# A change to a kernel

A Trainium2 kernel in Tile. Each change is traced through the code before it is run; then its result is given, and at the end why.

## The inputs

From the reference program:

~~~python
D_MODEL = 1024
BATCH = 1
SEQ = 128
DEPTH = 1
DEC_BATCH = 1
DEC_SEQ = 1024
PAST_LEN = 128
GRID_W = 64
CHUNK = 128
D_G = 1024
G_HEADS = 8
G_DIM = D_G // G_HEADS
D_RNN = 1024
LRU_HEADS = 16
LRU_DIM = D_RNN // LRU_HEADS
CONV_W = 4
CONV_PAD_L = 2
LRU_C = 8.0
D_FF = 4 * D_MODEL
N_MOD = 6
EPS = 1e-6
SPLITS = [D_G, 2 * D_G, 2 * D_G + D_RNN, 2 * D_G + 2 * D_RNN, 2 * D_G + 2 * D_RNN + D_MODEL]
IN_COLS = 2 * D_G + 2 * D_RNN + 2 * D_MODEL
kernel_name = "hybrid_gmlp_rglru_diffusion_step"
_drawn_inputs = setup_inputs
def setup_inputs(seed: int = 0) -> dict:
    key = jax.random.key(seed)
    ks = jax.random.split(key, 32)
    nrm = lambda k, s, sc: jax.random.normal(k, s, jnp.float32) * sc
    p_lam = jax.random.uniform(ks[20], (DEPTH, 2, D_RNN), jnp.float32, 0.9, 0.999)
    return {
        'x_prompt': nrm(ks[0], (BATCH, SEQ, D_MODEL), 1.0),
        'x_sample': nrm(ks[1], (DEC_BATCH, DEC_SEQ, D_MODEL), 1.0),
        'state_lru': nrm(ks[2], (DEC_BATCH, DEPTH, 2, D_RNN), 0.5),
        'c': nrm(ks[3], (DEC_BATCH, D_MODEL), 1.0),
        'c_ctx': nrm(ks[4], (D_MODEL,), 1.0),
        'w_ada': nrm(ks[5], (DEPTH, D_MODEL, N_MOD * D_MODEL), 0.5 * D_MODEL ** -0.5),
        'b_ada': nrm(ks[6], (DEPTH, N_MOD * D_MODEL), 0.01),
        'g_pre_mix': 1.0 + nrm(ks[7], (DEPTH, D_MODEL), 0.05),
        'g_post_mix': 1.0 + nrm(ks[8], (DEPTH, D_MODEL), 0.05),
        'g_pre_mlp': 1.0 + nrm(ks[9], (DEPTH, D_MODEL), 0.05),
        'g_post_mlp': 1.0 + nrm(ks[10], (DEPTH, D_MODEL), 0.05),
        'w_in': nrm(ks[11], (DEPTH, D_MODEL, IN_COLS), D_MODEL ** -0.5),
        'g_sgu': 1.0 + nrm(ks[12], (DEPTH, D_G), 0.05),
        'w_sp': nrm(ks[13], (DEPTH, G_HEADS, CHUNK, CHUNK), CHUNK ** -0.5),
        'b_sp': 1.0 + nrm(ks[14], (DEPTH, G_HEADS, CHUNK), 0.05),
        'conv_w': nrm(ks[15], (DEPTH, CONV_W, D_RNN), CONV_W ** -0.5),
        'conv_b': nrm(ks[16], (DEPTH, D_RNN), 0.01),
        'w_ra': nrm(ks[17], (DEPTH, 2, LRU_HEADS, LRU_DIM, LRU_DIM), LRU_DIM ** -0.5),
        'b_ra': nrm(ks[18], (DEPTH, 2, D_RNN), 0.1),
        'w_ri': nrm(ks[19], (DEPTH, 2, LRU_HEADS, LRU_DIM, LRU_DIM), LRU_DIM ** -0.5),
        'b_ri': nrm(ks[21], (DEPTH, 2, D_RNN), 0.1),
        'lam': jnp.log(p_lam) - jnp.log1p(-p_lam),
        'w_br_g': nrm(ks[22], (DEPTH, D_G, D_MODEL), D_G ** -0.5),
        'w_br_r': nrm(ks[23], (DEPTH, D_RNN, D_MODEL), D_RNN ** -0.5),
        'w_out': nrm(ks[24], (DEPTH, D_MODEL, D_MODEL), D_MODEL ** -0.5),
        'w_ff1': nrm(ks[25], (DEPTH, D_MODEL, D_FF), D_MODEL ** -0.5),
        'w_ff2': nrm(ks[26], (DEPTH, D_FF, D_MODEL), D_FF ** -0.5),
    }
def setup_inputs(seed=0):
    import zlib
    import numpy as np
    out = dict(_drawn_inputs(seed))
    spreads = {}
    factors = {'state_lru': 7.429,
     'g_post_mix': 4.33,
     'g_pre_mlp': 3.628,
     'g_post_mlp': 4.108,
     'g_sgu': 7.947,
     'b_sp': 8.0,
     'b_ra': 2.868}
    for name, (base, spread) in spreads.items():
        noise = np.random.default_rng([zlib.crc32(name.encode()), seed]).standard_normal(out[name].shape)
        drawn = base * np.exp(spread * noise) if base else spread * noise
        out[name] = __import__('jax').numpy.asarray(drawn.astype(out[name].dtype))
    for name, factor in factors.items():
        out[name] = (out[name] * factor).astype(out[name].dtype)
    return out
~~~

## The kernel

This version passes the check below. Parts that the changes do not touch are left out, as marked.

~~~python
from contextlib import ExitStack
import concourse.bass as bass
import concourse.tile as tile
from concourse import mybir
from concourse._compat import with_exitstack
from concourse.bass_isa import ReduceOp
F32 = mybir.dt.float32
F32R = mybir.dt.float32r
AF = mybir.ActivationFunctionType
ALU = mybir.AluOpType
PSUM = bass.MemoryType.PSUM
P = 128
D = 1024
KT = D // P
NS = 1024
NP = 128
NT = NS + NP
NTT = NT // P
CW = 384
NC3 = NT // CW
SLOTS = 48
V_CW, V_CB, V_BG, V_LAM, V_H0 = 0, 32, 40, 72, 88
V_GPM, V_GSG, V_C, V_GPL, V_BADA = 104, 112, 120, 136, 144
NV = 192
@with_exitstack
def tile_layer(ctx: ExitStack, tc: tile.TileContext, x, vec, rows, bsp, w_spT, ident_in, w_ada1, w_ada, w_in, w_gate,
               w_br_g, w_br_r, w_out, w_ff1, w_ff2, y_p, y_s, st_out):
    nc = tc.nc
    pe, act, dve, pool, sp = nc.tensor, nc.scalar, nc.vector, nc.gpsimd, nc.sync
    ctx.enter_context(tc.manual_schedule())
    cp = ctx.enter_context(tc.tile_pool(name="cp", bufs=1))
    up = ctx.enter_context(tc.tile_pool(name="up", bufs=SLOTS))
    cnt = [0]
    def U(name, dt=F32, shape=(P, NT)):
        cnt[0] += 1
        return up.tile(list(shape), dt, tag="u", name=f"{name}_{cnt[0]}")
    def C(name, shape, dt=F32):
        return cp.tile(list(shape), dt, tag=name, name=name)
    def f32(t):
        return t.bitcast(F32)
    def split(src, name, shape=(P, NT), eng=None):
        hi, lo = U(name + "h", F32R, shape), U(name + "l", F32R, shape)
        act.activation(hi, src, AF.Copy)
        (eng or dve).tensor_tensor(lo, src, f32(hi), op=ALU.subtract)
        return hi, lo
    def chunks(ap):
        return ap.rearrange("p (c n) -> p c n", c=NC3)
    d_mr = [tc.dram_tile([P, NT], F32, name=f"d_mr{j}") for j in range(KT)]
    d_yr = [tc.dram_tile([P, NT], F32, name=f"d_yr{j}") for j in range(KT - 1)]
    d_ta = [tc.dram_tile([P, NT], F32, name=f"d_ta{j}") for j in range(KT)]
    d_tb = [tc.dram_tile([P, NT], F32, name=f"d_tb{j}") for j in range(KT)]
    d_x1 = [tc.dram_tile([P, D], F32, name=f"d_xa{t}") for t in range(NTT)]
    d_mod = [[tc.dram_tile([1, D], F32, name=f"d_mod{m}{v}") for v in range(2)] for m in range(4)]
    V = C("V", [P, NV])
    ident = C("ident", [P, P])
    sp.dma_start(V, vec)
    sp.dma_start(ident, ident_in)
    expo = C("expo", [P, 16])
    pool.memset(expo, -0.5)
    sil = C("sil", [P, KT, 2])
    tmp16 = C("tmp16", [P, KT, 2])
    cv = V[:, V_C:V_C + 16].rearrange("p (v k) -> p k v", v=2)
    act.activation(tmp16, cv, AF.Tanh, scale=0.5)
    dve.scalar_tensor_tensor(sil, tmp16, 1.0, cv, op0=ALU.add, op1=ALU.mult)
    dve.tensor_scalar(sil, sil, 0.5, None, op0=ALU.mult)
    def rsqrt_mean(dst, ss, eps):
        pool.tensor_scalar(ss, ss, 1.0 / D, eps, op0=ALU.mult, op1=ALU.add)
        pool.tensor_tensor(dst, ss, expo[:, :dst.shape[-1]], op=ALU.pow)
    w_in_cols = {"u": 0, "xr": 16, "gr": 24, "ga": 32, "gb": 40}
    stream = []
    for j in range(KT):
        stream += [("xr", j), ("gr", j)] + ([("gb", j - 1)] if j else [])
    stream += [("gb", KT - 1)] + [("ga", j) for j in range(4)]
    stream += [("br", j) for j in range(KT)]
    stream += [("ga", j) for j in range(4, KT)]
    stream += [("u", j) for j in range(KT)]
    stream += [("bg", j) for j in range(KT)]
    stream += [("f1", j) for j in range(32)]
    def wsrc(kind, j):
        if kind in w_in_cols:
            return w_in[w_in_cols[kind] + j]
        return {"br": w_br_r, "bg": w_br_g, "f1": w_ff1}[kind][j]
    wraw, wconv, wopen = {}, {}, {}
    wpos = [0]
    def w_load(i):
        if i < len(stream) and i not in wraw:
            t = U("wr", F32, (P, D))
            sp.dma_start(t, wsrc(*stream[i]))
            wraw[i] = t
    def w_hi(i, eng=None):
        if i < len(stream) and i not in wconv:
            w_load(i)
            raw = wraw.pop(i)
            wraw[i] = None
            hi, lo = U("wh", F32R, (P, D)), U("wl", F32R, (P, D))
            if eng is None:
                act.activation(hi, raw, AF.Copy)
            else:
                eng.tensor_copy(hi, raw)
            wconv[i] = (hi, lo)
            wopen[i] = raw
    def w_lo(i, eng=None):
        if i in wopen:
            hi, lo = wconv[i]
            (eng or dve).tensor_tensor(lo, wopen.pop(i), f32(hi), op=ALU.subtract)
    def w_convert(i):
        w_hi(i)
        w_lo(i)
    def w_next(kind, j, ahead=True, load=True):
        i = wpos[0]
        assert stream[i] == (kind, j), (stream[i], kind, j)
        w_convert(i)
        wpos[0] += 1
        if load:
            w_load(i + 1)
            w_load(i + 2)
        if ahead:
            w_convert(i + 1)
        return wconv.pop(i)
    def kmm(ps, W, X, k, passes, cs=range(NC3)):
        for p in passes:
            w, v = ((W[0], 0), (W[0], 1), (W[1], 0))[p]
            for c in cs:
                pe.matmul(ps(c), w[:, k * P:(k + 1) * P], X[k][v](c), start=k == 0 and p == 0, stop=k == KT - 1 and p == 2)
    def colmm(ps, W, X, cs=range(NC3), ks=range(KT), between=None, at=()):
        n = 0
        for k in ks:
            for p in range(3):
                kmm(ps, W, X, k, (p,), cs)
                n += NC3
                if between is not None and n in at:
                    next(between)
    def acc(t):
        return lambda c: t[:, c * CW:(c + 1) * CW]
# ... lines 135 to 141 left out
    sils = U("sils", F32R, (P, KT, P))
    act.activation(sils, silp, AF.Copy)
    dve.tensor_tensor(tmp16, sil, f32(sils[:, :, 0:2]), op=ALU.subtract)
    act.activation(sils[:, :, 2:4], tmp16, AF.Copy)
    xt, wa = [], {}
    for t in range(NTT):
        xt.append(U("x", F32, (P, D)))
        sp.dma_start(xt[t], x[t * P:(t + 1) * P, :])
    def ada1_load(g):
        for k in range(KT):
            wa[g, k] = U("wa", F32, (P, D))
            sp.dma_start(wa[g, k], w_ada1[g, k])
    ada1_load(0)
    def ada1_split(g, k, eng=None):
        return split(wa.pop((g, k)), "wa", (P, D), eng)
    def ada1_whole(k, pm):
        w = wa.pop((0, k))
        for q in range(2):
            pe.matmul(pm[q], silp[:, k, :], w[:, q * 512:(q + 1) * 512], start=k == 0, stop=False)
    def ada1(k, pm, w):
        for q in range(2):
            for i in range(2):
                pe.matmul(pm[q], sils[:, k, :], w[i][:, q * 512:(q + 1) * 512], start=k == 0 and i == 0,
                          stop=k == KT - 1 and i == 1)
    def ada1_rows(pm):
        mrow = U("mrow", F32, (4, 2, 512))
        dve.tensor_copy(mrow[:, 0, :], pm[0][:4, :])
        act.activation(mrow[:, 1, :], pm[1][:4, :], AF.Copy)
        return mrow
    def ada1_cols(g, mrow, pmt):
        for i in range(8):
            pe.transpose(pmt[:, i * 4:i * 4 + 4], mrow[:, i // 4, i % 4 * P:(i % 4 + 1) * P], ident[:4, :4])
        o = A1B1.rearrange("p (m g k) v -> p m g k v", m=2, g=2)[:, :, g]
        pt = pmt[:, :32].rearrange("p (m k w v) -> p m k w v", m=2, k=4, w=2)
        bias = V[:, V_BADA:V_BADA + 16].rearrange("p (m g k) -> p m g k", m=2, g=2)[:, :, g]
        dve.tensor_tensor(o, pt[:, :, :, 0], bias.unsqueeze(3).to_broadcast([P, 2, 4, 2]), op=ALU.add)
        dve.tensor_tensor(o, o, pt[:, :, :, 1], op=ALU.add)
        gain = V[:, V_GPM + g * 4:V_GPM + g * 4 + 4].unsqueeze(2).to_broadcast([P, 4, 2])
        dve.scalar_tensor_tensor(o[:, 1], o[:, 1], 1.0, gain, op0=ALU.add, op1=ALU.mult)
    spl, e1, s1, s2, q1, sp2, sp4n, states = (
        C(n, [P, 16]) for n in ("spl", "e1", "s1", "s2", "q1", "sp2", "sp4n", "states"))
    hbg = C("hbg", [P, 32])
    def small():
# ... lines 185 to 202 left out
    pq = pqs.enter_context(tc.tile_pool(name="pq", bufs=2, space=PSUM, reuse_waits="tile"))
    def P1(name):
        cnt[0] += 1
        return pq.tile([P, 512], F32, tag="p1", name=f"{name}_{cnt[0]}")
    pm1 = [P1("pm") for q in range(2)]
    def warm_up(n):
        for i in range(n):
            pe.matmul(pm1[0], sils[:, 0, :], sils[:, :4, :].rearrange("p k n -> p (k n)"), start=True, stop=True)
    with tc.tile_pool(name="p0", bufs=2, space=PSUM, reuse_waits="tile") as p0:
        w_load(0)
# ... lines 213 to 215 left out
        def x_norm(t):
            act.activation(junk[:, :D], xt[t], AF.Square, accum_out=ss0[:, t:t + 1])
            rsqrt_mean(r0[:, t:t + 1], ss0[:, t:t + 1], 1e-6)
        def x_scale(t):
            dve.tensor_scalar(xt[t], xt[t], r0[:, t:t + 1], None, op0=ALU.mult)
        pts = {}
        def x_transpose(c, ks):
            for k in ks:
                pts[c, k] = p0.tile([P, CW], F32, tag="pt", name=f"pt{c}_{k}", bufs=4)
                for t in range(3):
                    pe.transpose(pts[c, k][:, t * P:(t + 1) * P], xt[3 * c + t][:, k * P:(k + 1) * P], ident)
        def x_evict(c, ks):
            for k in ks:
                o, pt = xT[k][:, c * CW:(c + 1) * CW], pts.pop((c, k))
                if k % 3 == 1:
                    act.activation(o, pt, AF.Copy)
                else:
                    dve.tensor_copy(o, pt)
        pm = [p0.tile([P, 512], F32, tag="pm", name=f"pm{q}", bufs=2) for q in range(2)]
# ... lines 235 to 239 left out
        x_transpose(*parts[0])
        xs = 4
        for i, part in enumerate(parts):
            new = i % 4 < 3 and xs < NTT
            if new:
                x_norm(xs)
            if i in (7, 9):
                ada1_whole((i - 7) // 2, pm)
# ... lines 248 to 250 left out
            if new:
                x_scale(xs)
                xs += 1
            if i in (9, 10):
                was[i - 5] = ada1_split(0, i - 5)
        del xt, junk
        for k in range(2, 4):
            ada1_whole(k, pm)
        for k in range(4, KT):
            if k not in was:
                was[k] = ada1_split(0, k)
            ada1(k, pm, was.pop(k))
        w_hi(0)
        w_lo(0, pool)
        w_hi(1)
        w_lo(1, pool)
        mrow = ada1_rows(pm)
        warm_up(6)
        pmt = p0.tile([P, CW], F32, tag="pt", name="pmt", bufs=4)
        ada1_cols(0, mrow, pmt)
        warm_up(9)
    with tc.tile_pool(name="pa", bufs=2, space=PSUM, reuse_waits="tile") as pa:
        bank3 = [0]
        def P3(name):
            cnt[0] += 1
            bank3[0] ^= 1
            return pa.tile([P, NC3, 512], F32, tag=f"p3{bank3[0]}", name=f"{name}_{cnt[0]}", bufs=1)
        def pc(t):
            return lambda c: t[:, c, :CW]
        hT, X = [], []
        def modulate(k):
            h, hi, lo = xT[k], U("hh", F32R), U("hl", F32R)
            for v, s in ((0, slice(0, NS)), (1, slice(NS, NT))):
                A, B = A1[:, k, v:v + 1], B1[:, k, v:v + 1]
                for c in (slice(0, CW), slice(CW, NS)) if (k, v) == (0, 0) else (s,):
                    act.activation(hi[:, c], h[:, c], AF.Identity, scale=A, bias=B)
                dve.tensor_scalar(h[:, s], h[:, s], A, B, op0=ALU.mult, op1=ALU.add)
            dve.tensor_tensor(lo, h, f32(hi), op=ALU.subtract)
            xT[k] = None
            hT.append((hi, lo))
            X.append((acc(hi), acc(lo)))
        W0, W1 = w_next("xr", 0, ahead=False, load=False), w_next("gr", 0, ahead=False, load=False)
        px, pg = P3("xr"), P3("gr")
        def ada1_step(ks):
            for k in ks:
                ada1(k, pm1, ada1_split(1, k, pool if k % 2 else None))
        both = ((px, W0), (pg, W1))
        modulate(0)
        modulate(1)
        def k_both(k):
            for passes in ((0, 2), (1,)):
                for ps, W in both:
                    kmm(pc(ps), W, X, k, passes)
# ... lines 304 to 306 left out
        modulate(2)
        colmm(pc(px), W0, X, ks=(2,))
        ada1_step((4, 5))
        modulate(3)
        ada1_step((6, 7))
        mrow = ada1_rows(pm1)
        colmm(pc(pg), W1, X, ks=(2,))
        ada1_cols(1, mrow, P1("pmt"))
        w_load(2)
        w_load(3)
        modulate(4)
        colmm(pc(px), W0, X, ks=(3,))
        colmm(pc(pg), W1, X, ks=(3,))
        k_both(4)
        del mrow, silp, sils, pm
        for k in range(5, KT):
            modulate(k)
            colmm(pc(px), W0, X, ks=(k,))
            colmm(pc(pg), W1, X, ks=(k,))
        del W0, W1
        w_convert(2)
        def gate_hi(j):
            raw = U("gwr", F32, (P, 512))
            sp.dma_start(raw, w_gate[j])
            w = U("gw", F32R, (P, 1024))
            pool.tensor_copy(w[:, :512], raw)
            return raw, w
        def gate_lo(raw, w):
            dve.tensor_tensor(w[:, 512:], raw, f32(w[:, :512]), op=ALU.subtract)
            return w
        def col_matmul(kind, j, between=None, at=(), ahead=False):
            W = w_next(kind, j, ahead=ahead)
            ps = P3(kind)
            colmm(pc(ps), W, X, between=between, at=at)
            return ps
        def xr_evict(ps):
            xr = U("xr")
            act.activation(chunks(xr), ps[:, :, :CW], AF.Copy)
            return xr
        def conv(j, xr):
            xc = U("xc")
            w = lambda k: V[:, V_CW + k * 8 + j:V_CW + k * 8 + j + 1]
            dve.tensor_scalar(xc, xr, w(2), V[:, V_CB + j:V_CB + j + 1], op0=ALU.mult, op1=ALU.add)
            for s, e in ((0, NS), (NS, NT)):
                for k, d in ((0, -2), (1, -1), (3, 1)):
                    a, b = max(s, s - d), min(e, e - d)
                    dve.scalar_tensor_tensor(xc[:, a:b], xr[:, a + d:b + d], w(k), xc[:, a:b], op0=ALU.mult, op1=ALU.add)
            return xc
        def gates(j, gw, xs):
            th = []
            def steps():
                for d in range(2):
                    th.extend([U("th"), U("th")])
                    for h in range(2):
                        ps = P3("g")
                        bank3[0] ^= 1
                        i = d * 2 + h
                        for w in range(2):
                            for c in range(NC3):
                                pe.matmul(ps[:, c, :CW], gw[:, w * 512 + i * P:w * 512 + (i + 1) * P], acc(xs[h])(c),
                                          start=w == 0, stop=w == 1)
                        col = (d * KT + j) * 2 + h
                        o = slice(h * 64, h * 64 + 64)
                        for g in range(2):
                            q = slice(g * 64, g * 64 + 64)
                            act.activation(chunks(th[2 * d + (g ^ h)][o, :]), ps[q, :, :CW], AF.Tanh, scale=0.5,
                                           bias=hbg[q, col:col + 1])
                        yield
            return th, steps()
        def head_hi(xc, xs, h):
            o = slice(h * 64, h * 64 + 64)
            act.activation(xs[h][o, :], xc[o, :], AF.Copy)
        def head_lo(xc, xs):
            for h in range(2):
                o, r = slice(h * 64, h * 64 + 64), slice(64 - h * 64, 128 - h * 64)
                dve.tensor_tensor(xs[h][r, :], xc[o, :], f32(xs[h][o, :]), op=ALU.subtract)
        def decay_tanh(j, th, d):
            tp = U("tp")
            c = slice(d * 8 + j, d * 8 + j + 1)
            act.activation(tp, th[2 * d], AF.Tanh, scale=sp2[:, c], bias=sp2[:, c])
            return tp
        def decay_exp(j, th, d):
            c = slice(d * 8 + j, d * 8 + j + 1)
            act.activation(th[2 * d], th[2 * d], AF.Exp, scale=sp4n[:, c], bias=sp4n[:, c])
        def decay(th, tps):
            for d in range(2):
                a = th[2 * d]
                dve.scalar_tensor_tensor(a, a, 1.0, tps[d], op0=ALU.add, op1=ALU.mult)
                dve.tensor_scalar(a, a, -1.0, 1.0, op0=ALU.mult, op1=ALU.add)
        def norm_act(tps):
            ms = [U("m") for d in range(2)]
            for d in range(2):
                act.activation(ms[d], tps[d], AF.Sqrt, scale=0.25)
            return ms
        def scan(j, d, xc, th, m):
            a, thi = th[2 * d], th[2 * d + 1]
            dve.scalar_tensor_tensor(m, m, 2.5e-7, xc, op0=ALU.max, op1=ALU.mult)
            dve.scalar_tensor_tensor(m, thi, 1.0, m, op0=ALU.add, op1=ALU.mult)
            dve.scalar_tensor_tensor(m, a, 1.0, m, op0=ALU.add, op1=ALU.mult)
            for s, e in ((0, NS), (NS, NT)):
                init = V[:, V_H0 + d * 8 + j:V_H0 + d * 8 + j + 1] if s == 0 else 0.0
                o, aa, bb = thi[:, s:e], a[:, s:e], m[:, s:e]
                if d:
                    o, aa, bb = o[:, ::-1], aa[:, ::-1], bb[:, ::-1]
                dve.tensor_tensor_scan(o, aa, bb, init, op0=ALU.mult, op1=ALU.add)
            last = NS if d else NT - 1
            pool.tensor_copy(states[:, d * 8 + j:d * 8 + j + 1], thi[:, last:last + 1])
        def finish(j, th):
            h = th[1]
            dve.tensor_tensor(h, h, th[3], op=ALU.add)
            y = U("yr")
            dve.tensor_tensor(y, h, gg.pop(j), op=ALU.mult)
            if j + 1 < KT:
                sp.dma_start(d_yr[j], y)
            else:
                yr[j] = y
        def gelu(ps):
            gg = U("gg")
            act.activation(chunks(gg), ps[:, :, :CW], AF.Gelu_apprx_tanh)
            return gg
        def gate_tanh(ps, name):
            t = U(name)
            act.activation(chunks(t), ps[:, :, :CW], AF.Tanh, scale=0.5)
            return t
        def gb_tanh(j, ps):
            sp.dma_start(d_tb[j], gate_tanh(ps, "tb"))
        def ga_tanh(j, ps):
            sp.dma_start(d_ta[j], gate_tanh(ps, "ta"))
        yr, yrs = {}, []
        warm = C("warm", [P, 1])
        pool.memset(warm, 0.0)
        gg, xcs = {}, {}
        def yr_load(js):
            for j in js:
                yr[j] = U("yrl")
                sp.dma_start(yr[j], d_yr[j])
        def yr_split(js):
            for j in js:
                yrs.append(split(yr.pop(j), "yr"))
        raw, gw = gate_hi(0)
        w_hi(3)
        w_lo(3)
        small()
        gate_lo(raw, gw)
        xr = xr_evict(px)
        gg[0] = gelu(pg)
        del px, pg
        xc = conv(0, xr)
        xs = [U("xs", F32R), U("xs", F32R)]
        for h in range(2):
            head_hi(xc, xs, h)
        head_lo(xc, xs)
        pgr = prev = steps = late = None
        def inner(steps, j, th, tps, nxt):
            next(steps)
            if nxt:
                head_hi(*nxt, 0)
            yield
            next(steps)
            if nxt:
                head_hi(*nxt, 1)
            yield
            for s in steps:
                yield
        for j in range(KT + 1):
            more = j + 1 < KT
            kx, kg = (("xr", j + 1), ("gr", j + 1)) if more else (("gb", j), ("ga", 0)) if j < KT else (("ga", 1), ("ga", 2))
            px = col_matmul(*kx, between=steps, at=(12, 30))
            if prev:
                xcp, thp, tps = prev
                for d in range(2):
                    tps.append(decay_tanh(j - 1, thp, d))
                for d in range(2):
                    decay_exp(j - 1, thp, d)
            if more:
                xr = xr_evict(px)
                xcn = conv(j + 1, xr)
                del xr
                nxt = xcn, [U("xs", F32R), U("xs", F32R)]
            else:
                if j < KT:
                    gb_tanh(j, px)
                else:
                    ga_tanh(1, px)
                nxt = None
            if prev:
                ms, tpp = norm_act(tps), tps
            act.activation(warm, warm, AF.Gelu_apprx_tanh)
            if j < KT:
                th, steps = gates(j, gw, xs)
                steps = inner(steps, j, th, [], nxt)
                del xs
            else:
                steps = None
            del px
            pgr = col_matmul(*kg, between=steps, at=(30, 54))
            if more:
                gg[j + 1] = gelu(pgr)
                w_convert(wpos[0])
            else:
                ga_tanh(kg[1], pgr)
            del pgr
            if late:
                finish(*late)
                late = None
            if prev:
                decay(thp, tpp)
                scan(j - 1, 0, xcp, thp, ms[0])
                del tpp
            if more:
                raw, gw = gate_hi(j + 1)
                pgb = col_matmul("gb", j)
                gb_tanh(j, pgb)
                del pgb
            i = wpos[0]
            w_hi(i)
            w_lo(i)
            w_hi(i + 1)
            if more:
                gate_lo(raw, gw)
                del raw
                head_lo(*nxt)
            w_lo(i + 1)
            if prev:
                scan(j - 1, 1, xcp, thp, ms[1])
                late = j - 1, thp
                del xcp, thp, ms
            if j == KT - 1:
                yr_load(range(3))
                yr_split(range(3))
            if j < KT:
                prev = xc, th, []
                del th
            if more:
                xc, xs = nxt
            del nxt
        yr_load(range(3, KT - 1))
        finish(*late)
        del xc, prev, gw, xcn, steps, late, tps
        yr_split(range(3, KT - 1))
        ga_tanh(3, col_matmul("ga", 3))
        yr_split((KT - 1,))
        pst = P1("pst")
        pe.transpose(pst[:16, :P], states, ident)
        sto = C("sto", [16, P])
        act.activation(sto, pst[:16, :P], AF.Copy)
        sp.dma_start(st_out, sto)
        rowt = {}
        def ada_load(m, k):
            raw = U("wa", F32, (P, D))
            sp.dma_start(raw, w_ada[k * P:(k + 1) * P, (2 + m) * D:(3 + m) * D])
            return raw
        ada_ready = {}
        ada_sums, ada_rows = [], []
        def ada_row():
            for m, v, t in ada_rows:
                sp.dma_start(d_mod[m][v], t[0:1, :])
            ada_rows.clear()
            if ada_sums:
                m, v, t = ada_sums.pop(0)
                o = U("adr", F32, (P, D))
                pool.partition_all_reduce(o, t, P, ReduceOp.add)
                ada_rows.append((m, v, o))
        def ada_steps():
            raws = [ada_load(0, k) for k in range(2)]
            yield
            for i in range(16):
                m = i // 4
                if i % 4 == 0:
                    a = [U("ada", F32, (P, D)) for v in range(2)]
                for k, raw in enumerate(raws):
                    for v in range(2):
                        sc = sil[:, i % 4 * 2 + k, v:v + 1]
                        if i % 4 == 0 and k == 0:
                            dve.tensor_scalar(a[v], raw, sc, None, op0=ALU.mult)
                        else:
                            dve.scalar_tensor_tensor(a[v], raw, sc, a[v], op0=ALU.mult, op1=ALU.add)
                raws, raw = None, None
# ... lines 585 to 587 left out
                if i < 15:
                    raws = [ada_load((i + 1) // 4, (i + 1) % 4 * 2 + k) for k in range(2)]
                yield
        ada = ada_steps()
        next(ada)
        wv = {}
        def wv_load(h, k):
            raw = U("wvr", F32, (P, 512))
            sp.dma_start(raw, w_in[48 + h * 4 + k // 2, :, (k % 2) * 512:(k % 2 + 1) * 512])
            w = U("wv", F32R, (P, 1024))
            act.activation(w[:, :512], raw, AF.Copy)
            dve.tensor_tensor(w[:, 512:], raw, f32(w[:, :512]), op=ALU.subtract)
            wv[h, k] = w
        Y = [(acc(h), acc(l)) for h, l in yrs]
        tbl = {}
        def tb_load(j):
            if j < KT:
                tbl[j] = U("tbl")
                sp.dma_start(tbl[j], d_tb[j])
        def ada_step():
            ada_row()
            next(ada, None)
        tb_load(0)
        for j in range(KT):
            W = w_next("br", j)
            tb_load(j + 1)
            ps = P3("br")
            colmm(pc(ps), W, Y)
            mr = U("mr")
            dve.scalar_tensor_tensor(chunks(mr), chunks(tbl.pop(j)), 1.0, ps[:, :, :CW], op0=ALU.add, op1=ALU.mult)
            sp.dma_start(d_mr[j], mr)
            ada_step()
            if j % 2 == 0:
                ada_step()
        del Y, yrs, mr
        def ga_matmul(j):
            W = w_next("ga", j)
            ps = P3("ga")
            colmm(pc(ps), W, X)
            ga_tanh(j, ps)
        ga_matmul(4)
        for k in range(KT):
            wv_load(0, k)
        ada_step()
        vt = []
        ssv, rv = C("ssv", [P, KT, NTT]), C("rv", [P, 16])
        for h in range(2):
            vt += [U("v", F32, (P, NTT, P)) for g in range(4)]
            for t in range(NTT):
                if h == 0 and t < KT:
                    wv_load(1, t)
                if h == 1 and t in (1, 4, 7):
                    ada_step()
                ps = P1("pv")
                for k in range(KT):
                    xh, xl = hT[k][0][:, t * P:(t + 1) * P], hT[k][1][:, t * P:(t + 1) * P]
                    pe.matmul(ps, xh, wv[h, k][:, :512], start=k == 0, stop=False)
                    pe.matmul(ps, xh, wv[h, k][:, 512:], start=False, stop=False)
                    pe.matmul(ps, xl, wv[h, k][:, :512], start=False, stop=k == KT - 1)
                for g in range(4):
                    act.activation(vt[h * 4 + g][:, t, :], ps[:, g * P:(g + 1) * P], AF.Gelu_apprx_tanh)
            for k in range(KT):
                del wv[h, k]
            for g in range(h * 4, h * 4 + 4):
                jk = U("jk", F32, (P, NTT, P))
                act.activation(jk, vt[g], AF.Square)
                dve.reduce_sum(ssv[:, g, :], jk, axis=mybir.AxisListType.X)
        ssum = C("ssum", [P, NTT])
        wsp = U("wsp", F32, (P, KT, P))
        sp.dma_start(wsp, w_spT)
        bspt = U("bsp", F32, (P, KT, P))
        sp.dma_start(bspt, bsp.to_broadcast([P, KT * P]).rearrange("p (g q) -> p g q", g=KT))
        for j in range(5, KT):
            ga_matmul(j)
            ada_step()
            if j == 5:
                dve.reduce_sum(ssum, ssv.rearrange("p g t -> p t g"), axis=mybir.AxisListType.X)
                rsqrt_mean(rv[:, :NTT], ssum, 1e-6)
            for g in range(3 * (j - 5), min(3 * (j - 4), KT)):
                dve.tensor_tensor(vt[g], vt[g], rv[:, :NTT].unsqueeze(2).to_broadcast([P, NTT, P]), op=ALU.mult)
        yg, ygs = [], []
        def yg_split(gs):
            for g in gs:
                ygs.append(split(yg[g], "yg"))
                yg[g] = None
        for g in range(KT):
            pss = P3("s")
            for n in range(NTT):
                pe.matmul(pss[:, n // 3, (n % 3) * P:(n % 3 + 1) * P], vt[g][:, n, :], wsp[:, g, :], start=True, stop=True)
            vt[g] = None
            s = U("s")
            act.activation(chunks(s), pss[:, :, :CW], AF.Copy, scale=V[:, V_GSG + g:V_GSG + g + 1])
            s3 = s.rearrange("p (n q) -> p n q", n=NTT)
            dve.tensor_tensor(s3, s3, bspt[:, g:g + 1, :].to_broadcast([P, NTT, P]), op=ALU.add)
            W = w_next("u", g)
            if g == KT - 1:
                yg_split(range(4))
            ps = P3("u")
            colmm(pc(ps), W, X)
            gu = U("gu")
            act.activation(chunks(gu), ps[:, :, :CW], AF.Gelu_apprx_tanh)
            dve.tensor_tensor(s, s, gu, op=ALU.mult)
            yg.append(s)
            del s, s3, gu
        del wsp, bspt, X, hT
        yg_split(range(4, KT))
        Y = [(acc(h), acc(l)) for h, l in ygs]
        GRP = ((0, 3), (3, 6), (6, 8))
        def KC(name):
            return [[[U(name + "h", F32R, (P, 3, CW)), U(name + "l", F32R, (P, 3, CW))] for c in range(NC3)] for g in range(3)]
        def kc(T, k, c, w):
            return T[k // 3][c][w][:, k % 3, :]
        wo = {}
        def wo_load(h, k):
            raw = U("wor", F32, (P, 512))
            sp.dma_start(raw, w_out[k * P:(k + 1) * P, h * 512:(h + 1) * 512])
            w = U("wo", F32R, (P, 1024))
            act.activation(w[:, :512], raw, AF.Copy)
            dve.tensor_tensor(w[:, 512:], raw, f32(w[:, :512]), op=ALU.subtract)
            wo[h, k] = w
        mg = [None] * 3
        mrl, tal = {}, {}
        def mr_load(j):
            mrl[j] = U("mrl")
            sp.dma_start(mrl[j], d_mr[j])
            tal[j] = U("tal")
            sp.dma_start(tal[j], d_ta[j])
        mr_load(0)
        for j in range(KT):
            last = j == KT - 1
            W = w_next("bg", j, ahead=not last, load=not last)
# ... lines 719 to 724 left out
            colmm(pc(ps), W, Y)
            t = tal.pop(j)
            dve.scalar_tensor_tensor(chunks(t), chunks(t), 1.0, ps[:, :, :CW], op0=ALU.add, op1=ALU.mult)
            dve.tensor_tensor(t, t, mrl.pop(j), op=ALU.add)
            if j % 3 == 0:
                mg[j // 3] = [[U("mgh", F32R, (P, 3, CW)), U("mgl", F32R, (P, 3, CW))] for c in range(NC3)]
            for c in range(NC3):
                act.activation(kc(mg, j, c, 0), acc(t)(c), AF.Copy)
                dve.tensor_tensor(kc(mg, j, c, 1), acc(t)(c), f32(kc(mg, j, c, 0)), op=ALU.subtract)
        del Y, ygs, t
    pqs.close()
    with tc.tile_pool(name="pb", bufs=8, space=PSUM, reuse_waits="tile") as pb:
        def P1(name):
            cnt[0] += 1
            return pb.tile([P, 512], F32, tag="p1", name=f"{name}_{cnt[0]}")
# ... lines 740 to 745 left out
        def grow(m, v):
            t, b, g = (U("grow", F32, (P, D)) for i in range(3))
            i = 0 if m == 0 else 1
            sp.dma_start(t, d_mod[m][v].to_broadcast([P, D]))
            sp.dma_start(b, rows[i:i + 1, :].to_broadcast([P, D]))
            sp.dma_start(g, rows[i + 2:i + 3, :].to_broadcast([P, D]))
            dve.tensor_tensor(t, t, b, op=ALU.add)
            dve.tensor_tensor(t, t, g, op=ALU.mult)
            return t
        sse, rse = C("sse", [P, 2 * NTT, 2]), C("rse", [P, 2 * NTT])
        h2 = [[None] * NC3 for _ in range(3)]
        def x_load(t):
            xx = U("xe", F32, (P, D))
            sp.dma_start(xx, x[t * P:(t + 1) * P, :])
            return xx
        xe = {0: x_load(0), 1: x_load(1)}
        def finish_e(t, xn):
            c, o = t // 3, (t % 3) * P
            v = 1 if t == NTT - 1 else 0
            if t % 3 == 0:
                for g in range(3):
                    h2[g][c] = [U("h2h", F32R, (P, 3, CW)), U("h2l", F32R, (P, 3, CW))]
            hf = U("h2f", F32, (P, KT, P))
            for g, (k0, k1) in enumerate(GRP):
                ps = P1("pt2")
                for k in range(k0, k1):
                    pe.transpose(ps[:, (k - k0) * P:(k - k0 + 1) * P], xn[:, k * P:(k + 1) * P], ident)
                for k in range(k0, k1):
                    act.activation(hf[:, k, :], ps[:, (k - k0) * P:(k - k0 + 1) * P], AF.Identity,
                                   scale=A2[v][:, k:k + 1], bias=B2[v][:, k:k + 1])
                dst = [h2[g][c][w][:, :k1 - k0, o:o + P] for w in range(2)]
                act.activation(dst[0], hf[:, k0:k1, :], AF.Copy)
                dve.tensor_tensor(dst[1], hf[:, k0:k1, :], f32(dst[0]), op=ALU.subtract)
        PRE = 2
        X2 = [((lambda c, k=k: kc(h2, k, c, 0)), (lambda c, k=k: kc(h2, k, c, 1))) for k in range(KT)]
        def pf(ps):
            return lambda c: ps[c][:, :CW]
        pend = None
        for t in range(NTT):
            c, o = t // 3, (t % 3) * P
            if t + 2 < NTT:
                xe[t + 2] = x_load(t + 2)
            ps = [P1("po"), P1("po")]
            jk = U("jk", F32, (P, D))
            if t == 0:
# ... lines 791 to 799 left out
            for h in range(2):
                for k in range(KT):
                    mh, ml = kc(mg, k, c, 0)[:, o:o + P], kc(mg, k, c, 1)[:, o:o + P]
                    w = wo[h, k]
                    pe.matmul(ps[h], mh, w[:, :512], start=k == 0, stop=False)
                    pe.matmul(ps[h], mh, w[:, 512:], start=False, stop=False)
                    pe.matmul(ps[h], ml, w[:, :512], start=False, stop=k == KT - 1)
                act.activation(jk[:, h * 512:(h + 1) * 512], ps[h], AF.Square, accum_out=sse[:, t, h:h + 1])
                if t == NTT - 1 and h == 0:
                    del w
                    for k in range(KT):
                        del wo[0, k]
                    for i in range(PRE):
                        w_convert(wpos[0] + i)
            if t % 3 == 2:
                for g in range(3):
                    mg[g][c] = None
            if t == NTT - 1:
                wo.clear()
                del w
            G = G1p if t == NTT - 1 else G1
            dve.tensor_tensor(sse[:, t, 0:1], sse[:, t, 0:1], sse[:, t, 1:2], op=ALU.add)
            rsqrt_mean(rse[:, t:t + 1], sse[:, t, 0:1], 4e-6)
            xx = xe.pop(t)
            for h in range(2):
                s = slice(h * 512, (h + 1) * 512)
# ... lines 826 to 838 left out
        for i in range(PRE):
            W = w_next("f1", i, ahead=False)
# ... lines 841 to 850 left out
        for W, ps in pre:
# ... lines 852 to 854 left out
        NH = 32
        accs = [None] * NTT
        ssf, rf, ssl = C("ssf", [P, NTT]), C("rf", [P, NTT]), C("ssl", [P, 2])
        def ff1(i):
            if i < PRE:
                ps = pre[i]
            else:
                W = w_next("f1", i)
                ps = [P1("pf") for c in range(NC3)]
                colmm(pf(ps), W, X2)
            f = U("f")
            for c in range(NC3):
                act.activation(f[:, c * CW:(c + 1) * CW], ps[c][:, :CW], AF.Relu)
            dve.tensor_tensor(f, f, f, op=ALU.mult)
            return split(f, "f")
        def w2_load(i):
            raw = U("w2r", F32, (P, D))
            sp.dma_start(raw, w_ff2[i * P:(i + 1) * P, :])
            hi, lo = U("w2h", F32R, (P, D)), U("w2l", F32R, (P, D))
            act.activation(hi, raw, AF.Copy)
            dve.tensor_tensor(lo, raw, f32(hi), op=ALU.subtract)
            return hi, lo
        x1l = {}
        def x1_load(t):
            x1l[t] = U("xl", F32, (P, D))
            sp.dma_start(x1l[t], d_x1[t])
        def norm_sum(t):
            a, u = accs[t], U("ag", F32, (P, D))
            jk = U("jk", F32, (P, D))
            act.activation(jk, a, AF.Square, accum_out=ssf[:, t:t + 1])
            rsqrt_mean(rf[:, t:t + 1], ssf[:, t:t + 1], 1e-6)
            dve.tensor_tensor(u, a, G2p if t == NTT - 1 else G2, op=ALU.mult)
            accs[t] = u
        def norm_out(t):
            u, xl = accs[t], x1l.pop(t)
            if t + 3 < NTT:
                x1_load(t + 3)
            dve.scalar_tensor_tensor(xl, u, rf[:, t:t + 1], xl, op0=ALU.mult, op1=ALU.add)
            sp.dma_start(y_p if t == NTT - 1 else y_s[t * P:(t + 1) * P, :], xl)
        def norm_last(t):
            a, xl, jk, u = accs[t], x1l.pop(t), U("jk", F32, (P, D)), U("ag", F32, (P, D))
            def half(h):
                s = slice(h * 512, (h + 1) * 512)
                act.activation(jk[:, s], a[:, s], AF.Square, accum_out=ssl[:, h:h + 1])
                dve.tensor_tensor(u[:, s], a[:, s], G2p[:, s], op=ALU.mult)
            def out():
                pool.tensor_tensor(ssf[:, t:t + 1], ssl[:, 0:1], ssl[:, 1:2], op=ALU.add)
                rsqrt_mean(rf[:, t:t + 1], ssf[:, t:t + 1], 1e-6)
                for h in range(2):
                    s = slice(h * 512, (h + 1) * 512)
                    dve.scalar_tensor_tensor(xl[:, s], u[:, s], rf[:, t:t + 1], xl[:, s], op0=ALU.mult, op1=ALU.add)
                    sp.dma_start(y_p[:, s], xl[:, s])
            return half, out
        def ff2(fs, ws, first=False, last=False):
            n = len(fs)
            blocks = ([(0, 1)] if last else [(0,), (1,)]) + [(t,) for t in range(2, NTT)]
# ... lines 911 to 939 left out
        def ff2_mm(ps, f, w, t, h, start, stop):
            fh, fl = (v[:, t * P:(t + 1) * P] for v in f)
            wh, wl = (v[:, h * 512:(h + 1) * 512] for v in w)
            pe.matmul(ps, fh, wh, start=start, stop=False)
            pe.matmul(ps, fh, wl, start=False, stop=False)
            pe.matmul(ps, fl, wh, start=False, stop=stop)
        groups = [(2 * i, 2 * i + 1) for i in range(14)] + [tuple(range(28, 32))]
        prev = None
# ... lines 948 to 963 left out
def kernel(**inputs):
# ... lines 965 to 967 left out
    I = {k: np.asarray(v) for k, v in inputs.items()}
    def ch(a):
        return a.reshape(-1, KT, P).transpose(2, 0, 1).reshape(P, -1)
    def cols(w):
        k, n = w.shape
        return w.reshape(k // P, P, n // P, P).transpose(2, 1, 0, 3).reshape(n // P, P, k)
# ... lines 974 to 994 left out
        ident=np.eye(P, dtype=np.float32),
# ... lines 996 to 1007 left out
    args = [nc.dram_tensor(k, a.shape, mybir.dt.from_np(a.dtype), kind="ExternalInput").ap() for k, a in arrays.items()]
    outs = (("y_p", (NP, D)), ("y_s", (NS, D)), ("st_out", (16, P)))
    args += [nc.dram_tensor(n, s, F32, kind="ExternalOutput").ap() for n, s in outs]
# ... lines 1011 to 1015 left out
~~~

## The check

Each version is built for the chip and then run in the instruction-level simulator with its race detector on. The run must end, and the outputs must be finite and agree with the reference within bounds. A version can fail by a data race, a semaphore race, a deadlock, NaN or inf, wrong values, a read of memory that it has not written, or a refusal by the build. The simulator fills memory that was never written with NaN and refuses most reads of bytes that still belong to an earlier tile. Tile gives a tile its slot at its first write; tiles of one tag take their slots in the order in which the code first writes them, while other ready work may be reordered; a deadlock over slots is found when the kernel is built. The race detector takes semaphore waits and drains, with what follows from them, as order. Queue order serves between TensorE's matmuls and transposes, except in the row-tile case below; on another engine it does not order a compute instruction's write after an earlier compute instruction's read, whatever the distance. It also counts as data races, when nothing orders them, two engines on one PSUM bank and 32-partition quadrant, reads included; two matmuls from different row tiles of one tiling mode into one bank and quadrant; and two Pool instructions in which different Q7 cores both read or both write the same 16 partitions, the cores being counted from each operand's start partition. A wait on an engine's compute instruction covers its earlier compute instructions. Most reads of SBUF or PSUM bytes last written under another tensor's name are refused, padding included.

## Change 1, to the kernel above

~~~diff
--- before.py
+++ after.py
@@ -70,9 +70,9 @@
     stream = []
     for j in range(KT):
         stream += [("xr", j), ("gr", j)] + ([("gb", j - 1)] if j else [])
-    stream += [("gb", KT - 1)] + [("ga", j) for j in range(4)]
+    stream += [("gb", KT - 1)] + [("ga", j) for j in range(5)]
     stream += [("br", j) for j in range(KT)]
-    stream += [("ga", j) for j in range(4, KT)]
+    stream += [("ga", j) for j in range(5, KT)]
     stream += [("u", j) for j in range(KT)]
     stream += [("bg", j) for j in range(KT)]
     stream += [("f1", j) for j in range(32)]
@@ -334,7 +334,7 @@
         def gate_lo(raw, w):
             dve.tensor_tensor(w[:, 512:], raw, f32(w[:, :512]), op=ALU.subtract)
             return w
-        def col_matmul(kind, j, between=None, at=(), ahead=False):
+        def col_matmul(kind, j, between=None, at=(), ahead=True):
             W = w_next(kind, j, ahead=ahead)
             ps = P3(kind)
             colmm(pc(ps), W, X, between=between, at=at)
@@ -456,101 +456,75 @@
         for h in range(2):
             head_hi(xc, xs, h)
         head_lo(xc, xs)
-        pgr = prev = steps = late = None
-        def inner(steps, j, th, tps, nxt):
-            next(steps)
-            if nxt:
-                head_hi(*nxt, 0)
-            yield
-            next(steps)
-            if nxt:
-                head_hi(*nxt, 1)
-            yield
-            for s in steps:
-                yield
+        del xr
+        prev = None
+        fill = [("gb", KT - 1)] + [("ga", j) for j in range(5)]
+        def fill_col(between=None, at=()):
+            kind, j = fill.pop(0)
+            ps = col_matmul(kind, j, between=between, at=at)
+            (gb_tanh if kind == "gb" else ga_tanh)(j, ps)
         for j in range(KT + 1):
             more = j + 1 < KT
-            kx, kg = (("xr", j + 1), ("gr", j + 1)) if more else (("gb", j), ("ga", 0)) if j < KT else (("ga", 1), ("ga", 2))
-            px = col_matmul(*kx, between=steps, at=(12, 30))
             if prev:
-                xcp, thp, tps = prev
-                for d in range(2):
-                    tps.append(decay_tanh(j - 1, thp, d))
+                xcp, thp = prev
+                tps = [decay_tanh(j - 1, thp, d) for d in range(2)]
                 for d in range(2):
                     decay_exp(j - 1, thp, d)
+                ms = norm_act(tps)
+                act.activation(warm, warm, AF.Gelu_apprx_tanh)
             if more:
+                px = col_matmul("xr", j + 1)
                 xr = xr_evict(px)
+                del px
+            else:
+                fill_col()
+            if prev:
+                decay(thp, tps)
+                scan(j - 1, 0, xcp, thp, ms[0])
+                del tps
+            steps = None
+            if j < KT:
+                th, steps = gates(j, gw, xs)
+                del xs
+            if more:
+                raw, gw = gate_hi(j + 1)
+                gg[j + 1] = gelu(col_matmul("gr", j + 1, between=steps, at=(42, 64)))
                 xcn = conv(j + 1, xr)
                 del xr
-                nxt = xcn, [U("xs", F32R), U("xs", F32R)]
+                gb_tanh(j, col_matmul("gb", j, between=steps, at=(18, 42)))
             else:
-                if j < KT:
-                    gb_tanh(j, px)
-                else:
-                    ga_tanh(1, px)
-                nxt = None
+                fill_col(steps, (42, 64) if steps else ())
+                if j == KT:
+                    yr_load(range(3, KT - 1))
+                fill_col(steps, (18, 42) if steps else ())
             if prev:
-                ms, tpp = norm_act(tps), tps
-            act.activation(warm, warm, AF.Gelu_apprx_tanh)
-            if j < KT:
-                th, steps = gates(j, gw, xs)
-                steps = inner(steps, j, th, [], nxt)
-                del xs
-            else:
-                steps = None
-            del px
-            pgr = col_matmul(*kg, between=steps, at=(30, 54))
-            if more:
-                gg[j + 1] = gelu(pgr)
-                w_convert(wpos[0])
-            else:
-                ga_tanh(kg[1], pgr)
-            del pgr
-            if late:
-                finish(*late)
-                late = None
-            if prev:
-                decay(thp, tpp)
-                scan(j - 1, 0, xcp, thp, ms[0])
-                del tpp
-            if more:
-                raw, gw = gate_hi(j + 1)
-                pgb = col_matmul("gb", j)
-                gb_tanh(j, pgb)
-                del pgb
-            i = wpos[0]
-            w_hi(i)
-            w_lo(i)
-            w_hi(i + 1)
+                scan(j - 1, 1, xcp, thp, ms[1])
+                finish(j - 1, thp)
+                del xcp, thp, ms
             if more:
                 gate_lo(raw, gw)
+                xsn = [U("xs", F32R), U("xs", F32R)]
+                for h in range(2):
+                    head_hi(xcn, xsn, h)
+                head_lo(xcn, xsn)
                 del raw
-                head_lo(*nxt)
-            w_lo(i + 1)
-            if prev:
-                scan(j - 1, 1, xcp, thp, ms[1])
-                late = j - 1, thp
-                del xcp, thp, ms
             if j == KT - 1:
                 yr_load(range(3))
                 yr_split(range(3))
             if j < KT:
-                prev = xc, th, []
+                prev = xc, th
                 del th
             if more:
-                xc, xs = nxt
-            del nxt
-        yr_load(range(3, KT - 1))
-        finish(*late)
-        del xc, prev, gw, xcn, steps, late, tps
-        yr_split(range(3, KT - 1))
-        ga_tanh(3, col_matmul("ga", 3))
-        yr_split((KT - 1,))
-        pst = P1("pst")
-        pe.transpose(pst[:16, :P], states, ident)
+                xc, xs = xcn, xsn
+                del xcn, xsn
+        del xc, prev, gw, steps
+        yr_split(range(3, KT))
         sto = C("sto", [16, P])
-        act.activation(sto, pst[:16, :P], AF.Copy)
-        sp.dma_start(st_out, sto)
+        def states_out():
+            pst = P1("pst")
+            pe.transpose(pst[:16, :P], states, ident)
+            act.activation(sto, pst[:16, :P], AF.Copy)
+            sp.dma_start(st_out, sto)
         rowt = {}
         def ada_load(m, k):
             raw = U("wa", F32, (P, D))
@@ -612,22 +586,24 @@
             W = w_next("br", j)
             tb_load(j + 1)
             ps = P3("br")
+            ada_step()
+            if j % 2 == 0:
+                ada_step()
             colmm(pc(ps), W, Y)
             mr = U("mr")
             dve.scalar_tensor_tensor(chunks(mr), chunks(tbl.pop(j)), 1.0, ps[:, :, :CW], op0=ALU.add, op1=ALU.mult)
             sp.dma_start(d_mr[j], mr)
-            ada_step()
-            if j % 2 == 0:
-                ada_step()
+            if j == 0:
+                states_out()
         del Y, yrs, mr
         def ga_matmul(j):
             W = w_next("ga", j)
             ps = P3("ga")
             colmm(pc(ps), W, X)
             ga_tanh(j, ps)
-        ga_matmul(4)
         for k in range(KT):
             wv_load(0, k)
+        ga_matmul(5)
         ada_step()
         vt = []
         ssv, rv = C("ssv", [P, KT, NTT]), C("rv", [P, 16])
@@ -636,7 +612,7 @@
             for t in range(NTT):
                 if h == 0 and t < KT:
                     wv_load(1, t)
-                if h == 1 and t in (1, 4, 7):
+                if h == 1 and t in (1, 3, 5, 7):
                     ada_step()
                 ps = P1("pv")
                 for k in range(KT):
@@ -657,13 +633,13 @@
         sp.dma_start(wsp, w_spT)
         bspt = U("bsp", F32, (P, KT, P))
         sp.dma_start(bspt, bsp.to_broadcast([P, KT * P]).rearrange("p (g q) -> p g q", g=KT))
-        for j in range(5, KT):
+        for j in range(6, KT):
             ga_matmul(j)
             ada_step()
-            if j == 5:
+            if j == 6:
                 dve.reduce_sum(ssum, ssv.rearrange("p g t -> p t g"), axis=mybir.AxisListType.X)
                 rsqrt_mean(rv[:, :NTT], ssum, 1e-6)
-            for g in range(3 * (j - 5), min(3 * (j - 4), KT)):
+            for g in range(4 * (j - 6), 4 * (j - 5)):
                 dve.tensor_tensor(vt[g], vt[g], rv[:, :NTT].unsqueeze(2).to_broadcast([P, NTT, P]), op=ALU.mult)
         yg, ygs = [], []
         def yg_split(gs):
~~~

### Trace

1. Hunks, in order.
- `stream`: `ga` 4 moves before the `br` block, so five `ga` entries come early and three late.
- `col_matmul`: the default becomes `ahead=True`, which affects the "wh"/"wl" tiles of tag "u".
- Main loop rewritten: `inner`, `nxt`, `late` and the explicit `w_hi`/`w_lo` calls go. `fill_col` comes in, `gates` steps are driven directly from "gr" at `(42, 64)` and "gb" at `(18, 42)`, and `scan`/`finish` move.
- Tail: `yr_split(range(3, KT))`, and the states transpose moves into `states_out()`.
- `br` loop: `ada_step` moves ahead of `colmm`, and `states_out()` runs after trip 0.
- `wv_load` now precedes `ga_matmul(5)`. The `h == 1` ada steps go from three to four, and the late `ga` loop covers 6 and 7 with 4 `vt` scalings each.

2. Weight order. The first two entries, `xr` 0 and `gr` 0, are taken before the loop. Trip j takes `xr` j+1, `gr` j+1, `gb` j, and the stream lists the same three. At j = 7 the three `fill_col` calls take `gb` 7, `ga` 0, `ga` 1. At j = 8 they take `ga` 2, 3, 4. `fill` holds 1 + 5 = 6 entries and is emptied exactly. `br` 0..7, `ga` 5, then 6 and 7 follow. The `assert stream[i] == (kind, j)` holds throughout.

3. Conversion. Does the removal of the explicit `w_hi`/`w_lo` leave a weight unwritten? `w_next` calls `w_convert(i)` itself, and `w_hi`/`w_lo` do nothing for an index already done. Indices 2 and 3 are converted before the loop. This closes.

4. Python names. `del xr` before the loop follows `conv(0, xr)`. `xs` is deleted at every j < 8 and rebound only when `more`. The final `del xc, prev, gw, steps` finds all four bound, with `steps` set to None at j = 8. `yr[7]` comes from `finish(7, ...)` at j = 8, and `yr_load(range(3, KT - 1))` gives 3..6, so `yr_split(range(3, KT))` has its five sources.

5. How often are the gate steps advanced? `gates` yields once per (d, h): (0,0), (0,1), (1,0), (1,1), so four `next` calls are needed to issue all matmuls and Tanh evictions. In `colmm`, `n` starts at 0 and grows by `n += NC3`. `NC3 = NT // CW` = 1152 // 384 = 3, and 8 k times 3 passes give n = 3, 6, ..., 72.
- "gr" with `(42, 64)`: 42 is the 14th value. 64 lies between 63 and 66 and is never equal to n, so this column makes one `next`.
- "gb" with `(18, 42)`: both are multiples of 3, so two calls.
The total is three. The removed settings `(12, 30)` and `(30, 54)` were all multiples of 3 and made four calls. Does another line drain the generator? The removed `inner` had `for s in steps`, but it too was advanced only from `colmm`. In the new loop nothing else touches `steps` before `steps = None` on the next trip. Step (1,1) is therefore never issued, on any trip j = 0..7; the fill columns at j = 7 use the same tuples.

6. What step (1,1) would have written: with d = 1, h = 1, `o` = partitions 64..127, and `th[2 * d + (g ^ h)]` is `th[3]` for g = 0 and `th[2]` for g = 1. Step (1,0) writes partitions 0..63 of both. So the upper halves of `th[2]` and `th[3]` are never written, while `th[0]` and `th[1]` are complete.

7. First reader: trip j = 1 runs `tps = [decay_tanh(j - 1, thp, d) for d in range(2)]`. With d = 1 this is `act.activation(tp, th[2], AF.Tanh, ...)` over all 128 partitions and 1152 columns. Partitions 64..127 of `th[2]` have no writer under that name. No memset covers them; `decay_exp` for d = 1 comes afterwards and reads the same bytes. The "u" slots have already served x, wa, xT and weight tiles, so those bytes most likely hold an earlier tile's data; a fresh slot would hold unwritten bytes. Either is a read of memory that this tile has not written.

8. Could slots deadlock at build before that? Live tiles of tag "u" at the start of a middle trip:
- `hT` 16, `xc` 1, `xs` 2, `prev` 5, `gg` 2, `gw` 1, next weights 3: 30.
- The undrained generator makes no further access to the last trip's `xs` and `gw`: still 30.
- Adding `tps` 2, `ms` 2 and `w_next` 3 gives 37.
- In "gb", with `th` 4, the new `raw`/`gw`, `xcn` and the weights, the count is about 43.
This is below `SLOTS = 48`.

9. The `br` loop: `hT` 16, `yrs` 16, weights 5, `tbl` 2, `mr` 1 give 40, and the ada raws, sums and rows add perhaps 6. Lines of `ada_steps` are left out, so this sum is not exact, but no excess shows. Ada calls: formerly 12 + 1 + 3 + 3 = 19, now 12 + 1 + 4 + 2 = 19.

10. PSUM: `gates` takes the tag opposite to the running column, because `P3` toggles `bank3` and the next line toggles it back. "xr" is evicted before the gate matmuls of "gr" reuse its tag, and "gr" is read by `gelu` before the "gb" gates reuse that one. Columns and gates thus stay in different banks, as the Trainium skill's PSUM page asks for overlapping engines. `states_out` uses the "p1" tag of `pq`, which is still open.

11. Late scalings: j = 6 does `vt` 0..3 and j = 7 does 4..7. `rv` is computed at j = 6 before them. All eight are covered.

12. Weighing: the missing fourth gate step is certain on every schedule and is met at the second trip. No slot, bank or ordering fault is seen ahead of it. NaN or wrong values would be only consequences of the same read. The forecast is a refused read of the unwritten upper half of `th[2]` in `decay_tanh`.

Verdict before the run: it reads memory that it has not written, or goes out of bounds (chance of passing: 3 in 100).

### Result

The version read memory that it had not written, or went out of bounds.

~~~text
RuntimeError: Attempt to read data for sbuf tensor th_122_1041 (id: 135) accessed memory that's potentially conflicting with
  - xT_8_134 (line 36, id: 21)
~~~

## Trying a fix

Steps 5 to 7 found this fault: the count never equals 64, so gate step (1,1) is missing. `th_122_1041` (id 135) is likely `th[2]`; its unwritten upper half still belongs to `xT_8_134` (line 36, id 21). Both tuples need a multiple of 3.

~~~diff
--- before.py
+++ after.py
@@ -489,10 +489,10 @@
             if more:
                 raw, gw = gate_hi(j + 1)
-                gg[j + 1] = gelu(col_matmul("gr", j + 1, between=steps, at=(42, 64)))
+                gg[j + 1] = gelu(col_matmul("gr", j + 1, between=steps, at=(42, 63)))
                 xcn = conv(j + 1, xr)
                 del xr
                 gb_tanh(j, col_matmul("gb", j, between=steps, at=(18, 42)))
             else:
-                fill_col(steps, (42, 64) if steps else ())
+                fill_col(steps, (42, 63) if steps else ())
                 if j == KT:
                     yr_load(range(3, KT - 1))
~~~

With 63 each trip from 0 to 7 makes four `next` calls, two per column, so all halves of the four `th` tiles are written before `decay_tanh`. The added step opens no tile of tag "u": both tiles for d = 1 already came with step (1,0). Its PSUM tile uses the tag opposite the running column. What remains is a later fault in the moved tail, the `br` loop or left-out lines; a count at trip 8 stays near 44 of 48. Chance of passing: 84 in 100.

The patched version passed the check.

The patched version passed in the simulator, though it was not run on a chip. The run confirms that with 63 in both tuples the unwritten read is gone, and that slots and the moved tail hold. It does not show which `th` tile was read. The patch cures the fault: the missing gate work is issued, no order is added and nothing of the change is given up. No other printed `at` tuple needs mending.

## Why change 1 failed

The rule that decides is in the code: `next(between)` runs only when `n` equals an entry of `at`, and an entry that `n` skips is dropped silently. `gates` must be advanced once for each (d, h).

Before the change, `(12, 30)` and `(30, 54)` gave all four calls through `inner`.

A chip would be harmed (not run): by the code, half the partitions of the second direction would use stale bytes of earlier tiles as gate values.

The trace in hindsight. Step 5 decided it. Step 6 names the unwritten halves correctly, and step 7 the likely first reader and the earlier tile's data, `xT` among its candidates.

The failing run reached the simulator, so step 8's doubt about a slot deadlock found at build is settled for that version, and the patched version's pass settles it there too. Step 9's "perhaps 6" was a guess resting on left-out lines of `ada_steps`.

To carry over. When a change retunes the points at which a generator is advanced inside a counted loop, list the values the counter really takes and check that the calls made are as many as the generator needs to issue all of its work.
